# A change to a kernel

A Trainium2 kernel in Tile. Each change is traced through the code before it is run; then its result is given, and at the end why.

## The inputs

From the reference program:

~~~python
D_MODEL = 1024
BATCH = 1
SEQ = 512
DEPTH = 2
GRID_W = 64
CTX_LEN = 256
EPS = 1e-6
CONV_DIM = 512
CONV_WIDTH = 31
MLSTM_HEADS = 4
MLSTM_QK = 64
MLSTM_V = 128
MLSTM_CHUNK = 64
AB_SIZES = (CONV_DIM, CONV_DIM, MLSTM_HEADS * MLSTM_QK, MLSTM_HEADS * MLSTM_QK,
            MLSTM_HEADS * MLSTM_V, MLSTM_HEADS * MLSTM_V, 4 * MLSTM_HEADS)
AB_IN = sum(AB_SIZES)
AB_OUT = CONV_DIM + MLSTM_HEADS * MLSTM_V
MLA_HEADS = 16
MLA_Q_LORA = 512
MLA_KV_LORA = 256
MLA_NOPE = 64
MLA_ROPE = 32
MLA_V = 64
MLA_QK = MLA_NOPE + MLA_ROPE
MLA_IN = MLA_Q_LORA + MLA_KV_LORA + MLA_ROPE
ROPE_BASE = 10000.0
ATTN_BLOCK = 128
FFN_DIM = 2816
FFN_CONV_WIDTH = 3
DA_HEADS = 4
DA_HEAD_DIM = 64
DA_V_DIM = 2 * DA_HEAD_DIM
DA_QK = 2 * DA_HEADS * DA_HEAD_DIM
DA_WIDTH = DA_HEADS * DA_V_DIM
DIL_GROUPS = ((128, 1), (512, 4), (2048, 16))
DB_HEADS = 8
DB_HEAD_DIM = 64
DB_WIDTH = DB_HEADS * DB_HEAD_DIM
N_BRANCH = 2
FFN_HIDDEN = -(-8 * D_MODEL // (3 * 256)) * 256
Q_BLOCK = 128
def setup_inputs(seed=0):
    out = dict(first_inputs(seed))
    for name, value in second_inputs(seed + 1).items():
        if name != "x":
            out[name + "_2"] = value
    return out
def setup_inputs(seed=0):
    import zlib
    import numpy as np
    out = dict(_drawn_inputs(seed))
    spreads = {}
    factors = {'ab_ln_b': 4.162,
     'mla_q_norm': 8.0,
     'mla_q_gain': 8.0,
     'mla_k_gain': 8.0,
     'ffn_conv_b': 4.343}
    for name, (base, spread) in spreads.items():
        noise = np.random.default_rng([zlib.crc32(name.encode()), seed]).standard_normal(out[name].shape)
        drawn = base * np.exp(spread * noise) if base else spread * noise
        out[name] = jnp.asarray(drawn.astype(out[name].dtype))
    for name, factor in factors.items():
        out[name] = (out[name] * factor).astype(out[name].dtype)
    return out
~~~

## The kernel

This version passes the check below. Parts that the changes do not touch are left out, as marked.

~~~python
import math
from contextlib import ExitStack
import numpy as np
import concourse.bass as bass
import concourse.tile as tile
import concourse.bacc as bacc
from concourse import mybir
from concourse.bass_utils import run_bass_kernel_spmd
F32 = mybir.dt.float32
F32R = mybir.dt.float32r
AF = mybir.ActivationFunctionType
ALU = mybir.AluOpType
AX = mybir.AxisListType
PSUM = bass.MemoryType.PSUM
P = 128
D = 1024
KD = 8
T = 512
TC = 256
TA = T + TC
EPS = 1e-6
BIG = -1e30
FF = 2816
NF = 22
PARTS = (4, 4, 4, 4, 3, 3)
WC = 1024
GELU_C = 0.7978845608028654
CONVW = 31
SEQ_B = (1, 0, 5, 4, 3, 2)
_PAR = {}
_off = 0
for _n, _w in (
    ("c", 8), ("c_ctx", 8), ("ada_b0", 48), ("ada_b1", 48), ("gate_bias", 1),
    ("conv_w", 4 * CONVW), ("conv_b", 4), ("ln_g", 4), ("ln_b", 4), ("head_gain", 4),
    ("q_norm", 4), ("kv_norm", 2), ("q_gain", 1), ("k_gain", 1), ("q_rope", 32), ("k_rope", 32),
    ("fcw0", 66), ("fcb0", 22), ("fcw1", 66), ("fcb1", 22),
    ("mix_pre0", 8), ("mix_post0", 8), ("ffn_pre0", 8), ("ffn_post0", 8), ("subln0", 1),
    ("mix_pre1", 8), ("mix_post1", 8), ("ffn_pre1", 8), ("ffn_post1", 8), ("subln1", 1),
):
    _PAR[_n] = (_off, _w)
    _off += _w
NPAR = _off
_CON = {}
_off = 0
for _n, _w in (
    ("I", 128), ("J", 128), ("NI", 128), ("NJ", 128), ("sel", 2), ("mF", 128), ("mB", 128),
    ("mcos", 64), ("msin", 64),
):
    _CON[_n] = (_off, _w)
    _off += _w
NCON = _off
def _consts():
    con = np.zeros((P, NCON), np.float32)
    def put(n, a):
        o, w = _CON[n]
        con[:, o : o + w] = a
    eye = np.eye(P, dtype=np.float32)
    put("I", eye)
    put("J", eye[::-1])
    put("NI", -eye)
    put("NJ", -eye[::-1])
    r = np.arange(P)
    sel = np.zeros((P, 2), np.float32)
    sel[r % 32 == 0, 0] = 1.0
    sel[r % 32 == 1, 1] = 1.0
    put("sel", sel)
    j, i = r[:, None], r[None, :]
    put("mF", np.where(i >= j, 0.0, BIG).astype(np.float32))
    put("mB", np.where(i <= j, 0.0, BIG).astype(np.float32))
    f32 = np.float32
    t = np.arange(T)
    inv = (f32(10000.0) ** (-np.arange(0, 16, 2, dtype=f32) / f32(16))).astype(f32)
    row, col = (t // 64).astype(f32), (t % 64).astype(f32)
    ang = np.concatenate([row[:, None] * inv, col[:, None] * inv], 1)
    put("mcos", np.cos(ang).astype(f32).reshape(4, P, 16).transpose(1, 0, 2).reshape(P, 64))
    put("msin", np.sin(ang).astype(f32).reshape(4, P, 16).transpose(1, 0, 2).reshape(P, 64))
    return con
def _rope2():
    f32 = np.float32
    inv = (f32(1.0) / (f32(10000.0) ** (np.arange(0, 64, 2, dtype=f32) / f32(64)))).astype(f32)
    ang = np.arange(T, dtype=f32)[:, None] * inv[None, :]
    c, s = np.cos(ang).astype(f32).T, np.sin(ang).astype(f32).T
    cc = np.concatenate([c, c, c, c], 0)
    ss = np.concatenate([-s, s, -s, s], 0)
    return np.ascontiguousarray(np.stack([cc, ss], 1))
V0 = (448, 64, 192, 320)
TX = T + 64
def _dilmask():
    m = np.full((P, 4, 512), BIG, np.float32)
    i = np.arange(P)
    tok = [(t + np.arange(P)) % T for t in V0]
    for b in range(4):
        tq = b + 4 * i
        for s in range(4):
            rows = i // 32 == s
            tk = np.concatenate([tok[s], tok[(s + 1) % 4]])
            m[rows, b, :256] = np.where(np.abs(tk[None, :] - tq[:, None]) <= 64, 0.0, BIG)[rows]
        dt = np.abs(i[:, None] - i[None, :])
        m[:, b, 256:384] = np.where(dt <= 64, 0.0, BIG)
        m[:, b, 384:512] = np.where(dt % 4 == 0, 0.0, BIG)
    return m
def _chunks(w, kt, mc):
    k, m = w.shape
    a = w.reshape(k // (P * kt), kt, P, m // mc, mc)
    a = a.transpose(3, 0, 2, 1, 4)
    return np.ascontiguousarray(a).reshape(-1, P, kt * mc)
def _cols(v, n):
    return np.ascontiguousarray(np.asarray(v).reshape(n, P).T)
def host(inputs):
    g = {k: np.asarray(v) for k, v in inputs.items()}
    a = {}
    a["xT"] = np.ascontiguousarray(
        np.concatenate([g["ctx"][0], g["x"][0]], 0).T.reshape(KD, P, TA)
    )
    par = np.zeros((P, NPAR), np.float32)
    def put(n, v):
        o, w = _PAR[n]
        v = np.asarray(v)
        par[: v.shape[0], o : o + w] = v.reshape(v.shape[0], w)
    put("c", _cols(g["c"], 8))
    put("c_ctx", _cols(g["c_ctx"], 8))
    for l in range(2):
        put(f"ada_b{l}", _cols(g["ada_b"][l], 48))
        put(f"fcw{l}", g["ffn_conv_w"][l].reshape(3, NF, P).transpose(2, 1, 0))
        put(f"fcb{l}", _cols(g["ffn_conv_b"][l], NF))
        put(f"mix_pre{l}", _cols(g["norm_mix_pre_2"][l], 8))
        put(f"mix_post{l}", _cols(g["norm_mix_post_2"][l], 8))
        put(f"ffn_pre{l}", _cols(g["norm_ffn_pre_2"][l], 8))
        put(f"ffn_post{l}", _cols(g["norm_ffn_post_2"][l], 8))
        put(f"subln{l}", _cols(g["subln_g_2"][l], 1))
    put("gate_bias", g["ab_gate_bias"][0].reshape(16, 1))
    put("conv_w", g["ab_conv_w"][0].reshape(CONVW, 4, P).transpose(2, 1, 0))
    put("conv_b", _cols(g["ab_conv_b"][0], 4))
    put("ln_g", _cols(g["ab_ln_g"][0], 4))
    put("ln_b", _cols(g["ab_ln_b"][0], 4))
    put("head_gain", _cols(g["ab_head_gain"][0], 4))
    put("q_norm", _cols(g["mla_q_norm"][0], 4))
    put("kv_norm", _cols(g["mla_kv_norm"][0], 2))
    rp = np.concatenate([np.arange(0, 32, 2), np.arange(1, 32, 2)])
    for n in ("q", "k"):
        v = g[f"mla_{n}_gain"][0]
        put(f"{n}_gain", np.concatenate([v[:64], np.ones(32, np.float32)]).reshape(96, 1))
        put(f"{n}_rope", np.broadcast_to(v[64:][rp].reshape(1, 32), (P, 32)))
# ... lines 144 to 180 left out
    for l in range(2):
# ... lines 182 to 184 left out
        vs = [w[:, 1024:1536]]
        qs = []
        for gi in range(3):
            b = 1536 * (gi + 1)
            qs.append(w[:, b : b + 512].reshape(D, 4, P))
            qs.append(w[:, b + 512 : b + 1024].reshape(D, 4, P))
            vs.append(w[:, b + 1024 : b + 1536])
        a[f"d_v{l}"] = _chunks(np.concatenate(vs, 1), 2, 512)
        a[f"l_qk{l}"] = _chunks(np.stack(qs, 2).reshape(D, 3072), 8, P)
        gt = w[:, 6144:].reshape(D, 2, 8, P).transpose(0, 2, 1, 3).reshape(D, 2048)
        a[f"d_gt{l}"] = _chunks(gt, 8, P)
# ... lines 196 to 198 left out
class Prog:
    def __init__(self, tc, I, dbg=None):
        self.tc, self.nc, self.I = tc, tc.nc, I
        self.dbg = dbg
        self.cnt = 0
    def par(self, n, lo=0, hi=None, rows=P):
        o, w = _PAR[n]
        return self.par_t[:rows, o + lo : o + (w if hi is None else hi)]
    def con(self, n):
        o, w = _CON[n]
        return self.con_t[:, o : o + w]
    def dump(self, name, aps):
        if self.dbg is None or name not in self.dbg:
            return
        for i, ap in enumerate(aps):
            c = 0
            for q in ap if isinstance(ap, list) else [ap]:
                self.nc.sync.dma_start(self.dbg[name][i][:, c : c + q.shape[1]], q)
                c += q.shape[1]
    def small(self, shape, name, dtype=F32):
        self.cnt += 1
        return self.sm.tile(shape, dtype, name=f"{name}_{self.cnt}", tag=name)
    def ps(self, tag="mm"):
        self.cnt += 1
        return self.psp.tile([P, 512], F32, name=f"ps_{tag}_{self.cnt}", tag=tag)
    def tl(self, pool, shape, tag, dtype=F32, bufs=None):
        self.cnt += 1
        return pool.tile(shape, dtype, name=f"{tag}_{self.cnt}", tag=tag, bufs=bufs)
    def raw(self, src, n=WC):
        t = self.tl(self.wp, [P, WC], "raw")
        self.nc.sync.dma_start(t[:, :n], src)
        return t
    def weights(self, src, n=WC):
        r = self.raw(src, n)
        h = self.tl(self.wp, [P, WC], "whi", F32R)
        l = self.tl(self.wp, [P, WC], "wlo", F32R)
        self.nc.scalar.copy(h[:, :n], r[:, :n])
        self.nc.vector.tensor_tensor(l[:, :n], r[:, :n], h[:, :n].bitcast(F32), ALU.subtract)
        return h, l
    def split(self, hi, lo, src, scale=None, bias=None):
        nc = self.nc
        if bias is not None:
            nc.scalar.activation(hi, src, AF.Identity, bias=bias)
            nc.vector.scalar_tensor_tensor(lo, src, bias, hi.bitcast(F32), ALU.add, ALU.subtract)
        elif scale is not None:
            nc.scalar.activation(hi, src, AF.Copy, scale=scale)
            nc.vector.scalar_tensor_tensor(lo, src, scale, hi.bitcast(F32), ALU.mult, ALU.subtract)
        else:
            nc.scalar.copy(hi, src)
            nc.vector.tensor_tensor(lo, src, hi.bitcast(F32), ALU.subtract)
    def mm3(self, out, a, b, first, last):
        mm = self.nc.tensor.matmul
        mm(out, a[0], b[0], start=first, stop=False)
        mm(out, a[0], b[1], start=False, stop=False)
        mm(out, a[1], b[0], start=False, stop=last)
    def fm(self, wts, rhs, segs, m=P, tag="mm"):
        mm = self.nc.tensor.matmul
        outs = [self.ps(tag) for _ in segs]
        n = len(wts)
        for k, (wh, wl, c) in enumerate(wts):
            xh, xl = rhs[k]
            for (w, x, f, s) in (
                (wh, xh, k == 0, False), (wh, xl, False, False), (wl, xh, False, k == n - 1)
            ):
                for o, (lo, hi) in zip(outs, segs):
                    mm(o[:m, : hi - lo], w[:, c : c + m], x[:, lo:hi], start=f, stop=s)
        return outs
    def tm(self, lhss, wts, n, tags=("mm",) * 5 + ("st",)):
        mm = self.nc.tensor.matmul
        outs = [self.ps(t) for _, t in zip(lhss, tags)]
        for k, (wh, wl, c) in enumerate(wts):
            ws = slice(c, c + n)
            for o, lhs in zip(outs, lhss):
                ah, al = lhs[k]
                mm(o[:, :n], ah, wh[:, ws], start=(k == 0), stop=False)
                mm(o[:, :n], ah, wl[:, ws], start=False, stop=False)
                mm(o[:, :n], al, wh[:, ws], start=False, stop=(k == len(wts) - 1))
        return outs
    def rstd(self, blocks, dim, eps, name, src=None):
        nc = self.nc
        n = len(blocks)
        st = self.ps("st")
        for i, b in enumerate(blocks):
            for p0, c in b if isinstance(b, list) else [(0, b)]:
                nc.tensor.matmul(
                    st[p0 : p0 + c.shape[1], i : i + 1], c, self.ones[: c.shape[0], 0:1], start=True, stop=True
                )
        return self.rstd_of(st[:, :n], n, dim, eps, name)
    def rstd_of(self, ss, n, dim, eps, name):
        nc = self.nc
        v = self.small([P, n], "rv_" + name)
        nc.vector.tensor_scalar(v, ss, 1.0 / dim, eps, ALU.mult, ALU.add)
        r = self.small([P, n], "rs_" + name)
        nc.gpsimd.tensor_tensor(r, v, self.nhalf[:, :n], ALU.pow)
        return r
    def over(self, cols, out, mat="I"):
        for i, c in enumerate(cols):
            self.nc.tensor.matmul(
                out[:, i * P : (i + 1) * P], c.to_broadcast([P, P]), self.con(mat), start=True, stop=True
            )
        return out
    def xs(self, k, a, b):
        return self.xl[k][:, a - TC : b - TC] if a >= TC else self.xc[k][:, a:b]
    def silu_c(self):
        nc = self.nc
        th = self.small([P, 16], "cth")
        cs = self.par_t[:, _PAR["c"][0] : _PAR["c"][0] + 16]
        nc.scalar.activation(th, cs, AF.Tanh, scale=0.5)
        s = self.small([P, 16], "csl")
        nc.vector.scalar_tensor_tensor(s, th, 1.0, cs, ALU.add, ALU.mult)
        nc.vector.memset(self.sc, 0.0)
        for i in range(2):
            nc.vector.tensor_scalar_mul(self.sc[:, :, i : i + 1], s[:, 8 * i : 8 * i + 8].unsqueeze(2), 0.5)
    def ada(self, layer, ch):
        nc = self.nc
        ps = self.ps("ad")
        for kg in range(4):
# ... lines 316 to 323 left out
            if kg < 3:
                yield
        row = self.tl(self.adp, [P, 512], "adarow")
        nc.scalar.copy(row, ps)
# ... lines 328 to 337 left out
        if ch in (2, 3, 8, 9):
            nc.vector.tensor_scalar_add(mod[:, 4 * ch : 4 * ch + 4, :], mod[:, 4 * ch : 4 * ch + 4, :], 1.0)
        yield
    def side(self, n=1):
        for _ in range(n):
            next(self.side_work, None)
    def m(self, layer, s, d, i):
        return self.mod[layer][:, 8 * s + d, i : i + 1]
# ... lines 346 to 357 left out
        Rl = self.ps("st")
# ... lines 359 to 362 left out
            Rc = self.ps("st")
# ... lines 364 to 372 left out
    SEG = [(TC, TA), (0, TC)]
    def fmk(self, src, rhs, segs, n=KD):
        wh, wl = self.weights(src, n * P)
        return self.fm([(wh, wl, P * k) for k in range(n)], rhs, segs)
    def mixer0(self, hs):
        nc, tc, I = self.nc, self.tc, self.I
        SEG = self.SEG
        with tc.tile_pool(name="m0hm", bufs=1) as hmp:
            hm = [hmp.tile([P, TA], F32, name=f"hm{h}") for h in range(4)]
            with tc.tile_pool(name="m0a", bufs=1) as mp, tc.tile_pool(name="m0t", bufs=2) as tp:
# ... lines 383 to 391 left out
                for i in range(4):
                    t = mp.tile([P, TA], F32, name=f"qk{i}")
                    for o, (a, b) in zip(self.fmk(I["ab_fm"][i], hs, SEG), SEG):
                        nc.scalar.activation(t[:, a:b], o[:, : b - a], AF.Copy, scale=1.0 if i < 2 else 0.125)
                    qk.append(t)
                    self.side(2)
                wv = [self.weights(I["ab_v"][i]) for i in range(4)]
                os = self.tm(
# ... lines 400 to 403 left out
                for tb, o in enumerate(os):
                    t = mp.tile([P, 4, 129], F32, name=f"v1_{tb}")
# ... lines 406 to 410 left out
            with tc.tile_pool(name="m0b", bufs=1) as mp, tc.tile_pool(name="m0c", bufs=2) as tp:
                cw = mp.tile([P, 4 * CONVW], F32, name="cw")
# ... lines 413 to 415 left out
                for j in range(4):
# ... lines 417 to 420 left out
                    hl = [mp.tile([P, TA], F32R, name=f"mx{j}{i}") for i in range(2)]
                    self.split(hl[0], hl[1], th, scale=0.5)
                    mix[1].append(hl)
                mix[0] = [[self.tl(self.hp, [P, TA], "h", F32R) for _ in range(2)] for _ in range(4)]
                self.conv_norm(tp, accs, mix[0])
                mix = mix[0] + mix[1]
                self.dump("mix", [t.bitcast(F32) for hl in mix for t in hl])
                for d in range(KD):
                    for o, (a, b), i in zip(self.fmk(I["ab_o"][d], mix, SEG), SEG, (0, 1)):
# ... lines 430 to 432 left out
    def conv31(self, mp, tp, j, hs, cw):
        nc = self.nc
        self.side(2)
        SEG = self.SEG
        L = TA + 15
# ... lines 438 to 448 left out
        acc = mp.tile([P, L], F32, name=f"conv{j}")
# ... lines 450 to 465 left out
    def conv_norm(self, tp, accs, mix):
        nc = self.nc
        L = TA + 15
# ... lines 469 to 473 left out
        st = self.ps("st")
# ... lines 475 to 478 left out
        def both(cols):
            l, c = self.ps("st"), self.ps("st")
            self.over([cols[:, 2 + i : 3 + i] for i in range(4)], l)
            self.over([cols[:, i : i + 1] for i in range(2)], c)
            return ((TC, TA, TC + 15, l), (0, TC, 0, c))
        R = both(mu)
# ... lines 485 to 494 left out
        R = both(rs)
# ... lines 496 to 507 left out
    def gates0(self, mp, tp, G16):
        nc = self.nc
        pt = self.ps("st")
        for tb in range(6):
            nc.tensor.transpose(pt[:, 16 * tb : 16 * tb + 16], G16[:, tb * P : tb * P + P], self.con("I")[:16, :16])
        gt = mp.tile([P, 6, 2, 2, 4], F32, name="gt")
        nc.scalar.copy(gt.rearrange("p t d x h -> p (t d x h)"), pt[:, :96])
        f = mp.tile([P, 6, 2, 4], F32, name="g_f")
        z = mp.tile([P, 48], F32, name="g_z")
        e = mp.tile([P, 48], F32, name="g_e")
        z2 = mp.tile([P, 48], F32, name="g_z2")
        p = mp.tile([P, 48], F32, name="g_p")
# ... lines 520 to 533 left out
        LI = self.tl(tp, [P, TA], "S768", bufs=4)[:36]
        LF = self.tl(tp, [P, TA], "S768", bufs=4)[:36]
# ... lines 536 to 538 left out
                o = self.ps("st")
                for i in range((b - a) // P):
                    sb = s0 + i
                    nc.tensor.matmul(o[0:4, i * P : i * P + P], src(sb, 0), self.con("I"), start=True, stop=True)
# ... lines 543 to 550 left out
        F_ = self.tl(tp, [P, TA], "GB")[:36]
# ... lines 552 to 555 left out
        T3 = mp.tile([P, 3, 6, 36], F32, name="g_T3")
        for xi, src in enumerate((LI, LF, F_)):
            o = self.ps("st")
            for sb in range(6):
                nc.tensor.transpose(o[:, 36 * sb : 36 * sb + 36], src[:, sb * P : sb * P + P], self.con("I")[:36, :36])
            nc.scalar.copy(T3[:, xi].rearrange("p t c -> p (t c)"), o[:, :216])
        o = self.ps("st")
        ov = o[:, :72].rearrange("p (x t h) -> p x t h", x=3, t=6)
        nc.tensor.matmul(ov, self.con("J"), T3[:, :, :, 32:36], start=True, stop=True)
        TB = mp.tile([P, 3, 6, 4], F32, name="g_TB")
        nc.scalar.copy(TB.rearrange("p x t h -> p (x t h)"), o[:, :72])
        FLO = mp.tile([P, 6, 2, 4], F32, name="g_FLO")
# ... lines 568 to 570 left out
        def gcol(d, h, tb):
            return T3[:, 0, tb, h : h + 1] if d == 0 else TB[:, 0, SEQ_B[tb], h : h + 1]
        def Gcol(d, h, tb):
            return T3[:, 1, tb, h : h + 1] if d == 0 else T3[:, 1, SEQ_B[tb], 32 + h : 33 + h]
        return gcol, Gcol, FLO
    def mlstm(self, tp, q, k_, v1, gate, hm):
        nc = self.nc
        gcol, Gcol, FLO = gate
        for h in range(4):
            self.side(4)
            r0 = 64 * (h % 2)
            qh, kh = q[h // 2][r0 : r0 + 64], k_[h // 2][r0 : r0 + 64]
            S = {}
            GB = []
            for d in range(2):
                l, c = self.ps("st"), self.ps("st")
# ... lines 587 to 649 left out
                            start=(n == 0), stop=(n == len(js) - 1),
                        )
                    pn.append(o)
                    nc.vector.tensor_copy(den[:, d : d + 1], o[:, 128:129])
                nc.vector.scalar_tensor_tensor(rd, den, -1.0, den, ALU.mult, ALU.max)
                nc.vector.tensor_tensor(rd, rd, FLO[:, ib, :, h], ALU.max)
                nc.vector.reciprocal(rd, rd)
                nc.vector.tensor_scalar_mul(hs[:, ib, :], pn[0][:, :128], rd[:, 0:1])
                nc.vector.scalar_tensor_tensor(hs[:, ib, :], pn[1][:, :128], rd[:, 1:2], hs[:, ib, :], ALU.mult, ALU.add)
                sq = self.tl(tp, [P, P], "hsq")
                nc.scalar.activation(sq, hs[:, ib, :], AF.Square, accum_out=ss[:, ib : ib + 1])
            rs = self.rstd_of(ss, 6, 128, EPS, "l6")
            nc.vector.tensor_tensor(hs, hs, rs.unsqueeze(2).to_broadcast([P, 6, P]), ALU.mult)
            for a, b in ((0, TC), (TC, TA)):
                pt = self.ps("st")
                for i in range((b - a) // P):
                    nc.tensor.transpose(pt[:, i * P : i * P + P], hs[:, a // P + i, :], self.con("I"))
                nc.vector.tensor_scalar_mul(hm[h][:, a:b], pt[:, : b - a], self.par("head_gain", h, h + 1))
    def conv_ffn(self, layer, hs, ctx):
        nc, tc, I = self.nc, self.tc, self.I
        segs = self.SEG if ctx else self.SEG[:1]
        lo = 0 if ctx else TC
        W = TA - lo
        with tc.tile_pool(name=f"f{layer}", bufs=1) as fp:
            j0 = 0
            pend = None
            dn = 0
            for pi, kt in enumerate(PARTS):
                hid = []
                for j in range(j0, j0 + kt):
                    hid.append(self.ffn_pair(fp, layer, j, hs, segs, lo, W))
                    self.side(2)
                j0 += kt
                if pend is not None:
                    self.ffn_down(layer, *pend, segs, lo)
                pend = (pi, hid, dn)
                dn += kt * P * D
            self.ffn_down(layer, *pend, segs, lo)
    def ffn_pair(self, fp, layer, j, hs, segs, lo, W):
        nc = self.nc
        og = self.fmk(self.I[f"fup{layer}"][2 * j], hs, segs)
        ov = self.fmk(self.I[f"fup{layer}"][2 * j + 1], hs, segs)
        w = [self.par(f"fcw{layer}", 3 * j + i, 3 * j + i + 1) for i in range(3)]
        y = self.tl(fp, [P, W], "fy")
        for (a, b), o in zip(segs, og):
            a, b, n = a - lo, b - lo, b - a
            nc.scalar.activation(
                y[:, a:b], o[:, :n], AF.Identity, scale=w[1], bias=self.par(f"fcb{layer}", j, j + 1)
            )
            nc.vector.scalar_tensor_tensor(y[:, a + 1 : b], o[:, : n - 1], w[0], y[:, a + 1 : b], ALU.mult, ALU.add)
            nc.vector.scalar_tensor_tensor(y[:, a : b - 1], o[:, 1:n], w[2], y[:, a : b - 1], ALU.mult, ALU.add)
        t = self.tl(fp, [P, W], "ft")
        nc.scalar.activation(t, y, AF.Square, scale=math.sqrt(0.044715))
        nc.vector.scalar_tensor_tensor(t, t, 1.0, y, ALU.add, ALU.mult)
        nc.scalar.activation(t, t, AF.Tanh, scale=GELU_C)
        nc.vector.scalar_tensor_tensor(t, t, 1.0, y, ALU.add, ALU.mult)
        for (a, b), o in zip(segs, ov):
            a, b, n = a - lo, b - lo, b - a
            nc.vector.scalar_tensor_tensor(t[:, a:b], t[:, a:b], 0.5, o[:, :n], ALU.mult, ALU.mult)
        hl = (self.tl(fp, [P, W], "hid", F32R, bufs=16), self.tl(fp, [P, W], "hid", F32R, bufs=16))
        self.split(hl[0], hl[1], t)
        return hl
    def ffn_down(self, layer, pi, hid, off, segs, lo):
        nc = self.nc
        kt = len(hid)
        n = kt * 256
        segs = [(a - lo, b - lo) for a, b in segs]
        for m2 in range(4):
            src = self.I[f"fdn{layer}"][off + m2 * P * n : off + (m2 + 1) * P * n].rearrange("(p c) -> p c", p=P)
            wh, wl = self.weights(src, n)
            self.side()
            for mi in range(2):
                d = 2 * m2 + mi
                os = self.fm([(wh, wl, 256 * k + P * mi) for k in range(kt)], hid, segs)
                for o, (a, b), i in zip(os, segs, (0, 1)):
                    xs = self.xs(d, lo + a, lo + b)
                    nc.vector.scalar_tensor_tensor(xs, o[:, : b - a], self.m(layer, 5, d, i), xs, ALU.mult, ALU.add)
    def mixer1a(self, mp, hs):
        nc, tc, I = self.nc, self.tc, self.I
        SEG = self.SEG
        if True:
            cq = [[mp.tile([P, T], F32R, name=f"cq{k}{i}") for i in range(2)] for k in range(4)]
            ckv = [[mp.tile([P, TA], F32R, name=f"ckv{k}{i}") for i in range(2)] for k in range(2)]
            KR = mp.tile([P, 6, 32], F32, name="KR")
            krs = mp.tile([P, 6], F32, name="krs")
            with tc.tile_pool(name="m1t", bufs=2) as tp, self.psums(5, 3):
                acc = self.tl(tp, [P, TA], "sqa")
                for k in range(2):
                    s = acc if k == 0 else self.tl(tp, [P, TA], "sqt")
                    for o, (a, b) in zip(self.fmk(I["m_ckv"][k], hs, SEG), SEG):
                        self.split(ckv[k][0][:, a:b], ckv[k][1][:, a:b], o[:, : b - a], scale=self.par("kv_norm", k, k + 1))
                        nc.scalar.activation(s[:, a:b], o[:, : b - a], AF.Square)
                nc.gpsimd.tensor_tensor(acc, acc, s, ALU.add)
                rc = self.rstd([acc[:, i * P : i * P + P] for i in range(6)], 256, EPS, "rc")
                wh, wl = self.weights(I["m_kr"][0], 256)
                kr = self.tl(tp, [32, TA], "kr")
                for o, (a, b) in zip(self.fm([(wh, wl, 32 * k) for k in range(KD)], hs, SEG, m=32), SEG):
                    nc.scalar.copy(kr[:, a:b], o[:32, : b - a])
                pt = self.ps("st")
                for tb in range(6):
                    nc.tensor.transpose(pt[:, 32 * tb : 32 * tb + 32], kr[:, tb * P : tb * P + P], self.con("I")[:32, :32])
                k0 = self.tl(tp, [P, 6, 32], "k0")
                nc.scalar.copy(k0.rearrange("p t c -> p (t c)"), pt[:, :192])
                ksq = self.tl(tp, [P, 6, 32], "ksq")
                nc.vector.tensor_tensor(ksq, k0, k0, ALU.mult)
                nc.vector.tensor_reduce(krs, ksq, AX.X, ALU.add)
                tabs = {}
                for n in ("q", "k"):
                    tb_ = mp.tile([P, 4, 4, 16], F32, name=f"rt_{n}")
                    g = self.par(f"{n}_rope")
                    for i, (cs, lo) in enumerate((("mcos", 0), ("msin", 16), ("msin", 0), ("mcos", 16))):
                        nc.vector.tensor_tensor(
                            tb_[:, i], self.con(cs).rearrange("p (t c) -> p t c", t=4),
                            g[:, lo : lo + 16].unsqueeze(1).to_broadcast([P, 4, 16]), ALU.mult,
                        )
                    tabs[n] = tb_
                nc.vector.tensor_tensor(KR[:, 0:2], k0[:, 0:2], self.par("k_rope").unsqueeze(1).to_broadcast([P, 2, 32]), ALU.mult)
                tk = tabs["k"]
                t1 = self.tl(tp, [P, 4, 16], "t1")
                for o, i, j, op in ((0, 0, 1, ALU.subtract), (16, 2, 3, ALU.add)):
                    nc.vector.tensor_tensor(KR[:, 2:6, o : o + 16], k0[:, 2:6, 0:16], tk[:, i], ALU.mult)
                    nc.vector.tensor_tensor(t1, k0[:, 2:6, 16:32], tk[:, j], ALU.mult)
                    nc.vector.tensor_tensor(KR[:, 2:6, o : o + 16], KR[:, 2:6, o : o + 16], t1, op)
                acc = self.tl(tp, [P, TA], "sqa")
                for k in range(4):
                    (o,) = self.fmk(I["m_cq"][k], hs, SEG[:1])
                    self.split(cq[k][0], cq[k][1], o, scale=self.par("q_norm", k, k + 1))
                    if k == 0:
                        nc.scalar.activation(acc[:, :T], o, AF.Square)
                    else:
                        s = self.tl(tp, [P, TA], "sqt")
                        nc.scalar.activation(s[:, :T], o, AF.Square)
                        nc.gpsimd.tensor_tensor(acc[:, :T], acc[:, :T], s[:, :T], ALU.add)
                rq = self.rstd([acc[:, i * P : i * P + P] for i in range(4)], 512, EPS, "rq")
            self.lat = (cq, ckv, KR, krs, rc, rq, tabs)
    def mixer1b(self):
        nc, tc, I = self.nc, self.tc, self.I
        cq, ckv, KR, krs, rc, rq, tabs = self.lat
        if True:
            with tc.tile_pool(name="m1b", bufs=2) as tp, self.psums(2, 2, 2):
                for qd in range(4):
                    K, V = self.mla_kv(tp, qd, ckv, rc, KR, krs)
                    Q, qs = self.mla_q(tp, qd, cq, rq, tabs["q"])
                    ohl = [self.mla_pair(tp, K, V, Q, qs, 2 * i) for i in range(2)]
                    for mg in range(2):
                        w = self.weights(I["m_o"][mg * 4 + qd])
                        for di in range(4):
                            d = 4 * mg + di
                            (o,) = self.fm([(w[0], w[1], 512 * k + P * di) for k in range(2)], ohl, [(0, T)])
                            xs = self.xs(d, TC, TA)
                            nc.vector.scalar_tensor_tensor(xs, o, self.m(1, 2, d, 0), xs, ALU.mult, ALU.add)
    def mla_kv(self, tp, qd, ckv, rc, KR, krs):
        nc = self.nc
        w = self.weights(self.I["m_ukv"][qd])
        Ks, Vs = [], []
        for tb in range(6):
            sl = slice(tb * P, tb * P + P)
            (o,) = self.tm([[(c[0][:, sl], c[1][:, sl]) for c in ckv]], [(w[0], w[1], 512 * k) for k in range(2)], 512)
            v = self.tl(tp, [P, 256], "V", bufs=12)
            nc.scalar.activation(v, o[:, 256:512], AF.Copy, scale=rc[:, tb : tb + 1])
            k = self.tl(tp, [P, 4, 96], "K", bufs=12)
            nc.vector.tensor_scalar_mul(
                k[:, :, 0:64], o[:, 0:256].rearrange("p (h c) -> p h c", h=4), rc[:, tb : tb + 1]
            )
            sq = self.tl(tp, [P, 4, 96], "qsq")
            nc.scalar.activation(sq[:, :, 0:64], k[:, :, 0:64], AF.Square)
            ss = self.small([P, 4], "kss")
            nc.vector.tensor_reduce(ss, sq[:, :, 0:64], AX.X, ALU.add)
            nc.vector.tensor_scalar(ss, ss, krs[:, tb : tb + 1], 1.0, ALU.add, ALU.mult)
            rk = self.rstd_of(ss, 4, 96, EPS, "k4")
            nc.vector.tensor_tensor(k[:, :, 0:64], k[:, :, 0:64], rk.unsqueeze(2).to_broadcast([P, 4, 64]), ALU.mult)
            nc.vector.tensor_tensor(
                k[:, :, 64:96], KR[:, tb].unsqueeze(1).to_broadcast([P, 4, 32]),
                rk.unsqueeze(2).to_broadcast([P, 4, 32]), ALU.mult,
            )
            Ks.append(k)
            Vs.append(v)
        return Ks, Vs
    def mla_q(self, tp, qd, cq, rq, tab):
        nc = self.nc
        ws = [self.weights(self.I["m_uq"][qd * 2 + i], 768) for i in range(2)]
        Qs, scs = [], []
        for tb in range(4):
            sl = slice(tb * P, tb * P + P)
            (o,) = self.tm(
                [[(c[0][:, sl], c[1][:, sl]) for c in cq]],
                [(ws[k // 2][0], ws[k // 2][1], 384 * (k % 2)) for k in range(4)], 384,
            )
            q = self.tl(tp, [P, 4, 96], "Q", bufs=8)
            nc.scalar.activation(q.rearrange("p h c -> p (h c)"), o[:, :384], AF.Copy, scale=rq[:, tb : tb + 1])
            sq = self.tl(tp, [P, 4, 96], "qsq")
            nc.scalar.activation(sq, q, AF.Square)
            ss = self.small([P, 4], "kss")
            nc.vector.tensor_reduce(ss, sq, AX.X, ALU.add)
            r = self.rstd_of(ss, 4, 96, EPS, "k4")
            sc = self.tl(self.sm, [P, 2, 4], "qsc", bufs=8)
            nc.vector.tensor_scalar_mul(sc[:, 0], r, 96.0 ** -0.5)
            nc.vector.tensor_scalar_mul(sc[:, 1], r, -(96.0 ** -0.5))
            t = self.tl(tp, [P, 4, 4, 16], "rot")
            r1, r2 = q[:, :, 64:80], q[:, :, 80:96]
            for i, src in enumerate((r1, r2, r1, r2)):
                nc.gpsimd.tensor_tensor(t[:, i], src, tab[:, i, tb].unsqueeze(1).to_broadcast([P, 4, 16]), ALU.mult)
            nc.vector.tensor_tensor(r1, t[:, 0], t[:, 1], ALU.subtract)
            nc.vector.tensor_tensor(r2, t[:, 2], t[:, 3], ALU.add)
            Qs.append(q)
            scs.append(sc)
        return Qs, scs
    def mla_pair(self, tp, K, V, Q, qs, h0):
        nc = self.nc
        ident = self.con("I")
        kT, qT = [], []
        for h in (h0, h0 + 1):
            kt = self.tl(tp, [96, TA], "kT", bufs=4)
            for a, n in ((0, 4), (4, 2)):
                pt = self.ps("st")
                for i in range(n):
                    nc.tensor.transpose(pt[:96, i * P : i * P + P], K[a + i][:, h, :], ident)
                dst, src = kt[:, a * P : (a + n) * P], pt[:96, : n * P]
                if a == 0:
                    nc.scalar.activation(dst, src, AF.Copy, scale=self.par("k_gain", rows=96))
                else:
                    nc.vector.tensor_scalar_mul(dst, src, self.par("k_gain", rows=96))
            qt = self.tl(tp, [96, T], "qT", bufs=4)
            pt = self.ps("st")
            for i in range(4):
                nc.tensor.transpose(pt[:96, i * P : i * P + P], Q[i][:, h, :], ident)
            nc.scalar.activation(qt, pt[:96], AF.Copy, scale=self.par("q_gain", rows=96))
            kT.append(kt)
            qT.append(qt)
        hl = [self.tl(tp, [P, T], "mo", F32R, bufs=6) for _ in range(2)]
        for g in range(2):
            pTs = []
            for i, h in enumerate((h0, h0 + 1)):
                pT = self.tl(tp, [P, 6, 256], "pT", bufs=3)
                pTs.append(pT)
                for qi in range(2):
                    qb = 2 * g + qi
                    s = self.psp.two()
                    for c in range(2):
                        nc.tensor.matmul(
                            s[:, c, :384], qT[i][:, qb * P : qb * P + P], kT[i][:, c * 384 : c * 384 + 384],
                            start=True, stop=True,
                        )
                    mx = self.small([P, 1], "mx")
                    nc.vector.tensor_reduce(mx, s[:, :, :384], AX.XY, ALU.max)
                    nb = self.small([P, 1], "nb")
                    nc.vector.tensor_tensor(nb, mx, qs[qb][:, 1, h : h + 1], ALU.mult)
                    p = self.tl(tp, [P, TA], "p", bufs=4)
                    sm = self.small([P, 1], "sm")
                    nc.scalar.activation(
                        p.rearrange("p (c n) -> p c n", c=2), s[:, :, :384], AF.Exp, bias=nb,
                        scale=qs[qb][:, 0, h : h + 1], accum_out=sm,
                    )
                    rs = self.small([P, 1], "rsm")
                    nc.vector.reciprocal(rs, sm)
                    nc.vector.tensor_scalar_mul(p, p, rs)
                    for a, n in ((0, 4), (4, 2)):
                        pt = self.ps("st")
                        for j in range(n):
                            nc.tensor.transpose(pt[:, j * P : j * P + P], p[:, (a + j) * P : (a + j + 1) * P], ident)
                        dst = pT[:, a : a + n, qi * P : qi * P + P]
                        src = pt[:, : n * P].rearrange("p (k q) -> p k q", k=n)
                        if (a == 0) == (qi == 0):
                            nc.vector.tensor_copy(dst, src)
                        else:
                            nc.scalar.copy(dst, src)
            o = self.ps()[:, :256]
            for kb in range(6):
                for i, h in enumerate((h0, h0 + 1)):
                    nc.tensor.matmul(
                        o[64 * i : 64 * i + 64], V[kb][:, 64 * h : 64 * h + 64],
                        pTs[i][:, kb, :], start=(kb == 0), stop=(kb == 5),
                    )
            qs_ = slice(g * 256, g * 256 + 256)
            self.split(hl[0][:, qs_], hl[1][:, qs_], o)
        return hl
    def prenorm(self, tp, x, g, xg, atag="nacc", stag="nsq", wrap=False):
        nc = self.nc
        acc = self.tl(tp, [P, T], atag, bufs=self.NB[atag])
        for k in range(KD):
            self.split(xg[k][0][:, :T], xg[k][1][:, :T], x[k], scale=self.par(g, k, k + 1))
            if wrap:
                for t in xg[k]:
                    nc.gpsimd.tensor_copy(t[:, T:TX], t[:, :64])
            if k == 0:
                nc.scalar.activation(acc, x[k], AF.Square)
            else:
                s = self.tl(tp, [P, T], stag, bufs=self.NB[stag])
                nc.scalar.activation(s, x[k], AF.Square)
                nc.gpsimd.tensor_tensor(acc, acc, s, ALU.add)
        return acc
    NB = {"nacc": 1, "nsq": 2, "rsw": 3, "p": 4}
    def postnorm(self, x, y, acc, g):
        nc = self.nc
        r = self.rstd([acc[:, i * P : i * P + P] for i in range(4)], D, EPS, "x4")
        R = self.ps("st")
        self.over([r[:, i : i + 1] for i in range(4)], R)
        for k in range(KD):
            nc.vector.scalar_tensor_tensor(y[k], y[k], self.par(g, k, k + 1), R, ALU.mult, ALU.mult)
            nc.vector.tensor_tensor(x[k], x[k], y[k], ALU.add)
    def rope(self, ap, ps):
        nc = self.nc
        out = self.tl(ap, [P, T], "qk", bufs=self.QK)
        nc.scalar.copy(out, ps)
        sw = self.tl(ap, [P, T], "rsw", bufs=3)
        for a in (0, 64):
            nc.scalar.dma_start(sw[a : a + 32], out[a + 32 : a + 64])
            nc.scalar.dma_start(sw[a + 32 : a + 64], out[a : a + 32])
        nc.vector.tensor_tensor(out, out, self.CR, ALU.mult)
        nc.gpsimd.tensor_tensor(sw, sw, self.SR, ALU.mult)
        nc.vector.tensor_tensor(out, out, sw, ALU.add)
        return out
    QK = 11
    def mixer2(self, l, x):
        nc, tc, I = self.nc, self.tc, self.I
        with tc.tile_pool(name=f"ma{l}", bufs=2) as ap:
            xg = [[self.tl(self.xgp, [P, TX], "xg", F32R) for _ in range(2)] for _ in range(KD)]
            tab = ap.tile([P, 2, T], F32, name="rope2", bufs=1)
            nc.sync.dma_start(tab, I["rope2"])
            acc = self.prenorm(ap, x, f"mix_pre{l}", xg, "rsw", "p", True)
            av = acc.rearrange("p (i b) -> p i b", b=4)
            r = self.rstd(
                [acc[:, i * P : i * P + P] for i in range(4)] + [av[:, :, b] for b in range(4)]
                + [[(0, acc[:, 448:]), (64, acc[:, :64])]] + [acc[:, t : t + P] for t in V0[1:]], D, EPS, "x12",
            )
            Rp = self.ps("st")
            self.over([r[:, i : i + 1] for i in range(4)], Rp)
            R = ap.tile([P, T], F32, name="R", bufs=1)
            nc.scalar.copy(R, Rp)
            nc.vector.tensor_tensor(tab, tab, R.unsqueeze(1).to_broadcast([P, 2, T]), ALU.mult)
            self.CR, self.SR = tab[:, 0], tab[:, 1]
            dm = ap.tile([P, 4, T], F32, name="dmask", bufs=1)
            nc.sync.dma_start(dm, I["dmask"])
            lam = self.lam(ap, l)
            of = [self.tl(ap, [P, T], "of", bufs=8) for _ in range(8)]
            nat = [lambda a, b=b: a[:, b * P : b * P + P] for b in range(4)]
            cls = [lambda a, b=b: a[:, b:T:4] for b in range(4)]
            win = [lambda a, t=t: a[:, t : t + P] for t in V0]
            va = self.values(ap, l, 0, xg, nat, r, 0)
            for h in range(4):
                self.diff_head(ap, l, h, xg, va, lam, of[h])
            vs = [self.values(ap, l, 1, xg, win, r, 8)]
            vs += [self.values(ap, l, i, xg, cls, r, 4) for i in (2, 3)]
            for hp in range(4):
                self.dil_pair(ap, l, hp, xg, vs, dm, of[4 + hp])
            mg = self.merge(ap, l, xg, R, of)
            ys = []
            acc = self.tl(ap, [P, T], "rsw", bufs=3)
            for d in range(KD):
                (o,) = self.fmk(I[f"d_wo{l}"][d], mg, [(0, T)])
                y = self.tl(ap, [P, T], "v", bufs=12)
                nc.scalar.copy(y, o)
                ys.append(y)
                if d == 0:
                    nc.scalar.activation(acc, o, AF.Square)
                else:
                    s = self.tl(ap, [P, T], "p", bufs=4)
                    nc.scalar.activation(s, o, AF.Square)
                    nc.gpsimd.tensor_tensor(acc, acc, s, ALU.add)
            self.postnorm(x, ys, acc, f"mix_post{l}")
    def merge(self, ap, l, xg, R, of):
        nc, I = self.nc, self.I
        o2 = []
        for k in range(8):
            tags = ("v", 12) if k < 6 else ("qk", self.QK)
            hl = [self.tl(ap, [P, T], tags[0], F32R, bufs=tags[1]) for _ in range(2)]
            self.split(hl[0], hl[1], of[k])
            o2.append(hl)
        lows = [self.tl(ap, [P, 4, T], "pT", F32R) for _ in range(2)]
        def gates(d):
            out = []
            for i in range(2):
                (gq,) = self.fmk(I[f"d_gt{l}"][2 * d + i], xg, [(0, T)])
                gt = self.tl(ap, [P, T], "qk", bufs=self.QK)
                nc.vector.tensor_tensor(gt, gq, R, ALU.mult)
                nc.scalar.activation(gt, gt, AF.Tanh, scale=0.5)
                out.append(gt)
            return out
        mg = []
        todo = [gates(d) for d in range(3)]
        for d in range(KD):
# ... lines 1031 to 1035 left out
            nc.gpsimd.tensor_tensor(gts[0], gts[0], gts[1], ALU.add)
            hl = [self.tl(ap, [P, T], "of", F32R, bufs=8), lows[d // 4][:, d % 4]]
            self.split(hl[0], hl[1], gts[0], scale=0.5)
            mg.append(hl)
            if d + 3 < KD:
                todo.append(gates(d + 3))
# ... lines 1042 to 1058 left out
        mm = nc.tensor.matmul
# ... lines 1060 to 1079 left out
    def diff_head(self, ap, l, h, xg, va, lam, of):
# ... lines 1081 to 1092 left out
                s = self.ps("st")
# ... lines 1094 to 1107 left out
            pt = self.ps("st")
# ... lines 1109 to 1119 left out
        R = self.ps("st")
# ... lines 1121 to 1137 left out
                s = self.ps("st")
# ... lines 1139 to 1159 left out
                pt = self.ps("st")
# ... lines 1161 to 1167 left out
        mm = nc.tensor.matmul
# ... lines 1169 to 1184 left out
    def ffn2(self, l, x):
        nc, tc, I = self.nc, self.tc, self.I
        with tc.tile_pool(name=f"sf{l}", bufs=1) as fp, tc.tile_pool(name=f"st{l}", bufs=2) as tp:
# ... lines 1188 to 1190 left out
            Rp = self.ps("st")
            self.over([r[:, i : i + 1] for i in range(4)], Rp)
            R = fp.tile([P, T], F32, name="fR")
            nc.scalar.copy(R, Rp)
            ys = [fp.tile([P, T], F32, name=f"fy{k}") for k in range(KD)]
            acc = self.tl(tp, [P, T], "nacc", bufs=1)
            def pair(j):
# ... lines 1198 to 1205 left out
                nc.vector.scalar_tensor_tensor(gs, gs, 0.5, th, ALU.mult, ALU.mult)
                hl = [self.tl(tp, [P, T], "hid", F32R, bufs=16) for _ in range(2)]
                self.split(hl[0], hl[1], gs)
                return hl
            def down(pi, hid, off):
                kt = len(hid)
# ... lines 1212 to 1240 left out
    def psums(self, mm, st, two=0, **more):
        return Psums(self, dict(mm=mm, st=st, two=two, **more))
    def run(self, out, stop=None):
        nc, tc, I = self.nc, self.tc, self.I
        self.NPOOL = 10
        self.stop = stop
        with (
            tc.tile_pool(name="cons", bufs=1) as cp,
            tc.tile_pool(name="small", bufs=4) as self.sm,
            tc.tile_pool(name="w", bufs=3) as self.wp,
        ):
            self.par_t = cp.tile([P, NPAR], F32, name="par")
            self.con_t = cp.tile([P, NCON], F32, name="con")
            nc.sync.dma_start(self.par_t, I["par"])
            nc.sync.dma_start(self.con_t, I["con"])
            self.ones = cp.tile([P, 1], F32, name="ones")
            nc.vector.memset(self.ones, 1.0)
            self.nhalf = cp.tile([P, 64], F32, name="nhalf")
            nc.vector.memset(self.nhalf, -0.5)
            self.sc = cp.tile([P, 8, 32], F32, name="sc")
            self.mod = [cp.tile([P, 48, 2], F32, name=f"mod{l}") for l in range(2)]
            self.silu_c()
            self.side_work = (s for l in range(2) for ch in range(12) for s in self.ada(l, ch))
            with tc.tile_pool(name="xl", bufs=1) as xp, ExitStack() as late:
                self.xl = [xp.tile([P, T], F32, name=f"xl{k}") for k in range(KD)]
# ... lines 1266 to 1269 left out
                self.xgp = late.enter_context(tc.tile_pool(name="xg", bufs=16))
# ... lines 1271 to 1279 left out
    def block1(self):
        nc, tc, I = self.nc, self.tc, self.I
        def both():
            return [[c, t] for c, t in zip(self.xc, self.xl)]
        def norm(layer, s, ctx=True):
            h = [[self.tl(self.hp, [P, TA], "h", F32R) for _ in range(2)] for _ in range(KD)]
            with tc.tile_pool(name=f"n{layer}{s}", bufs=2) as tp:
                self.modulated(tp, layer, s, h, ctx)
            return h
        with (
            tc.tile_pool(name="xc", bufs=1) as xp, tc.tile_pool(name="ad", bufs=1) as self.adp,
            tc.tile_pool(name="h1", bufs=16) as self.hp,
        ):
            self.xc = [xp.tile([P, TC], F32, name=f"xc{k}") for k in range(KD)]
# ... lines 1294 to 1296 left out
            with self.psums(5, 2, ad=1):
                self.side(16)
                h = norm(0, 0)
                self.dump("h0", [t.bitcast(F32) for hl in h for t in hl])
                self.mixer0(h)
                self.dump("x0", both())
# ... lines 1303 to 1310 left out
            self.mixer1a(m1.enter_context(tc.tile_pool(name="m1", bufs=1, side="right")), h)
# ... lines 1312 to 1316 left out
        with tc.tile_pool(name="h2", bufs=16) as self.hp, self.psums(5, 2, ad=1):
            self.conv_ffn(1, norm(1, 3, False), False)
        return True
class Psums:
    def __init__(self, prog, n):
        self.prog, self.n, self.cnt = prog, n, 0
        self.pools = {}
    def __enter__(self):
        self.cms = []
        for k, n in self.n.items():
            if n:
                self.prog.cnt += 1
                cm = self.prog.tc.tile_pool(name=f"ps{k}{self.prog.cnt}", bufs=n, space=PSUM)
                self.pools[k] = cm.__enter__()
                self.cms.append(cm)
        self.before = getattr(self.prog, "psp", None)
        self.prog.psp = self
        return self
    def __exit__(self, *e):
        for cm in reversed(self.cms):
            cm.__exit__(*e)
        self.prog.psp = self.before
    def tile(self, shape, dt, name, tag):
        return self.pools[tag].tile(shape, dt, name=name, tag=tag)
    def two(self):
        self.prog.cnt += 1
        return self.pools["two"].tile([P, 2, 512], F32, name=f"two_{self.prog.cnt}", tag="two")
def kernel(**inputs):
    arrays = host(inputs)
    nc = bacc.Bacc("TRN2", target_bir_lowering=False, num_devices=1)
    ins = {k: nc.dram_tensor("in_" + k, list(v.shape), F32, kind="ExternalInput").ap() for k, v in arrays.items()}
    out = nc.dram_tensor("out_0_dram", [KD, P, T], F32, kind="ExternalOutput").ap()
    with tile.TileContext(nc) as tc:
        Prog(tc, ins).run(out)
    r = run_bass_kernel_spmd(nc, [{"in_" + k: v for k, v in arrays.items()}], core_ids=[0])
    y = np.asarray(r.results[0]["out_0_dram"]).reshape(D, T)
    return np.ascontiguousarray(y.T).reshape(1, T, D)
~~~

## The check

Each version is built for the chip and then run in the instruction-level simulator with its race detector on. The run must end, and the outputs must be finite and agree with the reference within bounds. A version can fail by a data race, a semaphore race, a deadlock, NaN or inf, wrong values, a read of memory that it has not written, or a refusal by the build. The simulator fills memory that was never written with NaN and refuses most reads of bytes that still belong to an earlier tile. Tile gives a tile its slot at its first write; tiles of one tag take their slots in the order in which the code first writes them, while other ready work may be reordered; a deadlock over slots is found when the kernel is built.

## Change 1, to the kernel above

~~~diff
--- before.py
+++ after.py
@@ -1,5 +1,6 @@
 import math
 from contextlib import ExitStack
+from itertools import chain
 import numpy as np
 import concourse.bass as bass
 import concourse.tile as tile
@@ -787,10 +788,12 @@
         cq, ckv, KR, krs, rc, rq, tabs = self.lat
         if True:
             with tc.tile_pool(name="m1b", bufs=2) as tp, self.psums(2, 2, 2):
-                for qd in range(4):
-                    K, V = self.mla_kv(tp, qd, ckv, rc, KR, krs)
-                    Q, qs = self.mla_q(tp, qd, cq, rq, tabs["q"])
-                    ohl = [self.mla_pair(tp, K, V, Q, qs, 2 * i) for i in range(2)]
+                new = {}
+                def make(qd):
+                    new[qd] = ([], [], [], [])
+                    yield from self.mla_q(tp, qd, cq, rq, tabs["q"], *new[qd][2:])
+                    yield from self.mla_kv(tp, qd, ckv, rc, KR, krs, *new[qd][:2])
+                def out(qd, ohl):
                     for mg in range(2):
                         w = self.weights(I["m_o"][mg * 4 + qd])
                         for di in range(4):
@@ -798,16 +801,27 @@
                             (o,) = self.fm([(w[0], w[1], 512 * k + P * di) for k in range(2)], ohl, [(0, T)])
                             xs = self.xs(d, TC, TA)
                             nc.vector.scalar_tensor_tensor(xs, o, self.m(1, 2, d, 0), xs, ALU.mult, ALU.add)
-    def mla_kv(self, tp, qd, ckv, rc, KR, krs):
+                            yield
+                for _ in make(0):
+                    pass
+                left = iter(())
+                for qd in range(4):
+                    K, V, Q, qs = new.pop(qd)
+                    self.side_work = chain(make(qd + 1) if qd < 3 else (), left)
+                    ohl = [self.mla_pair(tp, K, V, Q, qs, 2 * i) for i in range(2)]
+                    self.side(99)
+                    left = out(qd, ohl)
+                for _ in left:
+                    pass
+    def mla_kv(self, tp, qd, ckv, rc, KR, krs, Ks, Vs):
         nc = self.nc
         w = self.weights(self.I["m_ukv"][qd])
-        Ks, Vs = [], []
         for tb in range(6):
             sl = slice(tb * P, tb * P + P)
             (o,) = self.tm([[(c[0][:, sl], c[1][:, sl]) for c in ckv]], [(w[0], w[1], 512 * k) for k in range(2)], 512)
             v = self.tl(tp, [P, 256], "V", bufs=12)
             nc.scalar.activation(v, o[:, 256:512], AF.Copy, scale=rc[:, tb : tb + 1])
-            k = self.tl(tp, [P, 4, 96], "K", bufs=12)
+            k = self.tl(tp, [P, 4, 96], "K", bufs=11)
             nc.vector.tensor_scalar_mul(
                 k[:, :, 0:64], o[:, 0:256].rearrange("p (h c) -> p h c", h=4), rc[:, tb : tb + 1]
             )
@@ -824,11 +838,10 @@
             )
             Ks.append(k)
             Vs.append(v)
-        return Ks, Vs
-    def mla_q(self, tp, qd, cq, rq, tab):
+            yield
+    def mla_q(self, tp, qd, cq, rq, tab, Qs, scs):
         nc = self.nc
         ws = [self.weights(self.I["m_uq"][qd * 2 + i], 768) for i in range(2)]
-        Qs, scs = [], []
         for tb in range(4):
             sl = slice(tb * P, tb * P + P)
             (o,) = self.tm(
@@ -853,7 +866,7 @@
             nc.vector.tensor_tensor(r2, t[:, 2], t[:, 3], ALU.add)
             Qs.append(q)
             scs.append(sc)
-        return Qs, scs
+            yield
     def mla_pair(self, tp, K, V, Q, qs, h0):
         nc = self.nc
         ident = self.con("I")
@@ -876,7 +889,7 @@
             nc.scalar.activation(qt, pt[:96], AF.Copy, scale=self.par("q_gain", rows=96))
             kT.append(kt)
             qT.append(qt)
-        hl = [self.tl(tp, [P, T], "mo", F32R, bufs=6) for _ in range(2)]
+        hl = [self.tl(tp, [P, T], "mo", F32R, bufs=8) for _ in range(2)]
         for g in range(2):
             pTs = []
             for i, h in enumerate((h0, h0 + 1)):
@@ -885,6 +898,7 @@
                 for qi in range(2):
                     qb = 2 * g + qi
                     s = self.psp.two()
+                    self.side()
                     for c in range(2):
                         nc.tensor.matmul(
                             s[:, c, :384], qT[i][:, qb * P : qb * P + P], kT[i][:, c * 384 : c * 384 + 384],
~~~

### Trace

1. The hunks in order.
 - `from itertools import chain`: a new name.
 - `mixer1b`: generators `make(qd)` and `out(qd, ohl)`, the dict `new`, `self.side_work` replaced each round, `self.side(99)`, `left`.
 - `mla_kv`: fills the lists `Ks, Vs` and yields per `tb`. Tag "K" goes from 12 to 11 slots.
 - `mla_q`: fills `Qs, scs` and yields per `tb`.
 - `mla_pair`: "mo" goes from 6 to 8 slots, and `self.side()` stands between `s = self.psp.two()` and the score matmuls.

2. Names and argument order. `new[qd] = ([], [], [], [])` is unpacked by `K, V, Q, qs = new.pop(qd)`. `*new[qd][2:]` goes to `mla_q(..., Qs, scs)`, positions 2 and 3. `*new[qd][:2]` goes to `mla_kv(..., Ks, Vs)`, positions 0 and 1. `chain(..., left)` binds the old `left` object before `left = out(qd, ohl)` rebinds it, and `ohl` is passed as an argument, so no late binding occurs.

3. Trips by hand. `mla_pair` calls `side()` for g, i, qi = 2·2·2 = 8 times, so 16 per round.
 - Before the loop, `make(0)` is drained.
 - Round 0: the chain is `make(1)` then empty. Calls 1-4 give Q tb 0..3. Call 5 resumes `mla_q`, which ends, and enters `mla_kv`: weights and tb 0. Calls 5-8 give K/V tb 0..3 in pair 0; calls 9 and 10 give tb 4 and 5 in pair 1. Calls 11-16 find nothing and take the default `None`.
 - Round 1: `make(2)` takes calls 1-10. `out(0)` has 2·4 = 8 yields: calls 11-16 give six, and `self.side(99)` gives the remaining two.
 - Round 3: the chain is `()` then `out(2)`, done in calls 1-8. Then `out(3)` is drained by the last `for`.
 - Every `new.pop(qd)` thus finds lists of 6, 6, 4, 4. Each `out` runs once, in order; the sums into `xl` are the same sums.

4. Question: can 11 K slots hold two sets of six? K tiles are numbered 6·qd + tb. Tile 11 (qd 1, tb 5) needs the slot of tile 0. It is written at side call 10, in pair 1 of round 0. The last readers of tile 0 are `nc.tensor.transpose(..., K[a + i][:, h, :], ident)` for h = 2, 3, at the top of pair 1, before its first `side()`. They stand earlier in code than the write. Tile 10 (call 9) still has a never-used slot. Generally tile 6(qd+1)+5 needs tile 6·qd, with the same order. The wait is on earlier work only; no cycle closes.

5. The other tags with lengthened lives.
 - "V", 12: six read by `V[kb]` until the end of pair 1, plus six new. The next round's first V comes at call 5, after the older six have finished. Fits.
 - "Q", 8 and "qsc", 8: four being read plus four new. The following set is written in the next round, when the oldest four have had all their readers. Fits.
 - "mo", 8: round qd writes four tiles while `out(qd-1)` reads four. Round qd+1 writes into the slots of qd-1, whose readers ended by `side(99)` in round qd. With 8 this closes exactly.
 - "qsq", "rot", "kss", "rv_k4", "rs_k4": written and read inside one `tb` step, before its yield.

6. Weights, 3 slots each of raw/whi/wlo. `mla_q` holds two sets across four yields. Nothing else takes a set meanwhile, since `mla_pair` takes none and `out` stands behind `make` in the chain. `mla_kv` then takes one, which is held to tb 5; `out` takes one per `mg`. At most three are needed at a time, and each new set waits on readers that stand earlier.

7. PSUM. `self.psums(2, 2, 2)` is 2 + 2 + 2·2 = 8 banks, unchanged. Does `side()` after `two()` trap a slot? `s` has no write yet, so it has no slot yet, and the side work takes only "mm". Its accumulation groups in `tm` and `fm` end before the yield. The attention `o = self.ps()[:, :256]` is written after the loops, with no `side()` inside its group. Each "mm" tile occupies its own bank, so no foreign `start` clears the bits of `o`; the Trainium skill (PSUM page) puts the zero region at one bank × the quadrants written.

8. Question: is ada work thrown away by overwriting `self.side_work`? Printed totals: 2 layers × 12 chunks × (3 + 1) yields = 96. Printed pulls before this: `self.side(16)`, four `side(2)` in `mixer0`, four in `conv31`, four `side(4)` in `mlstm`, making 48; a `conv_ffn` gives 22·2 + 6·4 = 68. With layer 0's `conv_ffn` that is 116 ≥ 96. The call of that `conv_ffn` is in lines left out; the printed call is for layer 1, with `ctx` false. `self.adp` belongs to the `with` that holds `xc`, which is closed before the "h2" `with` that follows, so late ada work would have no pool anyway. Afterwards, `conv_ffn(1)` pulls from an exhausted chain and gets `None`.

9. Space: "mo" +2·2048 = 4096 B, "K" −1536 B, net +2560 B per partition. The visible sum:
 - m1b: qsq 3072, V 12288, K 16896, Q 12288, rot 2048, kT 12288, qT 8192, mo 16384, pT 18432, p 12288 = 114176.
 - m1: cq 16384, ckv 12288, KR 768, krs 32, tables 2048 = 31520.
 - xl 16384, w 9·4096 = 36864, constants about 7970.
 - Together about 206,900 B. The limit of about 208 KiB is about 212,800 B (the Trainium skill, SBUF page), leaving some 5,900 B for "small". Its tags are four slots of 32 to 64 B each ("qsc" eight), about thirty of them, roughly 4.7 KB.
 It fits by about 1.2 KB if `xc` and "h1" are closed when `mixer1b` runs. The indentation and `side="right"` for "m1" are consistent with that, but the lines are left out.

10. Operands and engines: the instructions are the same as before, only moved. No GpSimd access reaches PSUM: the `rot` multiplies read `q` and `tab` in SBUF, and the `pow` reads `v` in SBUF. `out` writes `xl` through `self.xs`, and nothing in `make` or `mla_pair` reads `xl`, so delaying it by a round changes no value. Tile draws the semaphores from tile accesses, so the moved reads keep their order.

11. Weighing. No certain fault was found. The tightest spots are the K slot at tile 11, closed by pair 1's transposes standing before its first `side()`, and the SBUF total, which leaves about 1.2 KB by estimate. The residual risk is a refusal for space, or unseen lines around `block1`. The forecast is a pass.

Verdict before the run: it passes the check (chance of passing: 86 in 100).

### Result

The version passed the check.

## Why change 1 passed

A near version deadlocked:

~~~text
DeadlockException: Deadlock detected!
Tile mo_1888_10613 (needed by I-10788, InstTensorCopy from kernel.py::248) is waiting for a slot of tag 'mo' of pool 'm1b' (bufs=6); all of that tag's slots are held by mo_1490_9325, mo_1491_9326, mo_1641_9819, mo_1642_9820, mo_1737_10119, mo_1738_10120.
Tile whi_2076_11248 (needed by I-11250, InstTensorCopy from kernel.py::236) is waiting for a slot of tag 'whi' of pool 'w' (bufs=3); all of that tag's slots are held by whi_1966_10857, whi_2003_10995, whi_2006_11001.
[cut]
~~~

From that version to this one:

~~~diff
--- before.py
+++ after.py
@@ -822,5 +822,5 @@
             v = self.tl(tp, [P, 256], "V", bufs=12)
             nc.scalar.activation(v, o[:, 256:512], AF.Copy, scale=rc[:, tb : tb + 1])
-            k = self.tl(tp, [P, 4, 96], "K", bufs=12)
+            k = self.tl(tp, [P, 4, 96], "K", bufs=11)
             nc.vector.tensor_scalar_mul(
                 k[:, :, 0:64], o[:, 0:256].rearrange("p (h c) -> p h c", h=4), rc[:, tb : tb + 1]
@@ -890,5 +890,5 @@
             kT.append(kt)
             qT.append(qt)
-        hl = [self.tl(tp, [P, T], "mo", F32R, bufs=6) for _ in range(2)]
+        hl = [self.tl(tp, [P, T], "mo", F32R, bufs=8) for _ in range(2)]
         for g in range(2):
             pTs = []
~~~

The easiest break was the life of the "mo" tiles. Each `mla_pair` takes two, so a round takes four. `left = out(qd, ohl)` delays their readers, eight steps that each read all four tiles, into the next round, behind the next `make`.

Count rounds 1 and 2. `make` uses side calls 1 to 10, so `out` starts at call 11. Pair 1's tiles are first written by `self.split(hl[0][:, qs_], ...)` after its g = 0 loop, just after call 12. Two of `out`'s eight steps have then been issued; the other six, later in code, still read all four old tiles. So four old, two of pair 0 and two of pair 1 must live together: eight.

`hl = [self.tl(tp, [P, T], "mo", F32R, bufs=8) ...]` gives exactly that. The next reuse, a round later, meets readers that `self.side(99)` has already issued.

The near version's `bufs=6` shows it. `mo_1888_10613` waits while the three pairs of tiles made before it hold every slot: by the count above, four of the old round and two of pair 0. The `whi` wait is likely the blocked remainder behind it; the message is cut. The rule, that a first write waiting on readers later in code can close a cycle, comes from the message and Tile's slot order. "K" at 11 is safe because pair 1's transposes read the oldest tile before call 10 rewrites its slot.

The trace in hindsight. The forecast was right. Step 5 decided it: four "mo" tiles being written beside four being read, "With 8 this closes exactly", released by `side(99)`. The call count it needs is in step 3, with `out` starting at call 11. Step 4's count for "K" holds as well. Step 11 named "K" and SBUF as the tightest spots, although the near version failed on "mo".

Step 8 rested on left-out calls of `conv_ffn`, `conv31` and `mlstm`, and step 9 on the left-out closing of `xc` and on a guess of about 4.7 KB for "small". The pass settles that the build found room and no slot cycle. It does not confirm the 1.2 KB margin or the ada count, and it settles nothing about the chip.

To carry over. When a consumer of pooled tiles is deferred into the next round behind other side work, count the tiles alive at the first write of each new tile, by the side-call number, and give that tag as many slots as the largest count.
